# A change to a kernel

A Trainium2 kernel in raw Bass. Each change is traced through the code before it is run; then its result is given, and at the end why.

## The inputs

From the reference program:

~~~python
D_MODEL = 1024
BATCH = 1
SEQ = 256
DEPTH = 2
HEAD_DIM = 64
NSA_HEADS = 8
NSA_KV_HEADS = 2
NSA_GROUP = NSA_HEADS // NSA_KV_HEADS
MOBA_HEADS = 8
MIX_WIDTH = (NSA_HEADS + MOBA_HEADS) * HEAD_DIM
ROT_DIM = HEAD_DIM // 4
ROPE_THETA = 500000.0
CMP_LEN = 32
CMP_STRIDE = 16
CMP_HIDDEN = 256
SLC_BLOCK = 64
SLC_TOPN = 16
WINDOW = 512
MOBA_BLOCK = 256
MOBA_TOPK = 3
Q_BLOCK = 128
SLC_CHUNK = 128
MOBA_CHUNK = 32
D_FF = 2816
EPS = 1e-6
NEG = -1e30
FORCE_BONUS = 1e4
NSA_Q_COLS = NSA_HEADS * HEAD_DIM
NSA_KV_COLS = 3 * 2 * NSA_KV_HEADS * HEAD_DIM
NSA_GATE_COLS = NSA_HEADS * 3
MOBA_COLS = 3 * MOBA_HEADS * HEAD_DIM
IN_COLS = NSA_Q_COLS + NSA_KV_COLS + NSA_GATE_COLS + MOBA_COLS
A_HEADS = 8
IDX_HEADS = 4
IDX_DIM = 64
TOPK_MAX = 256
B_HEADS = 4
B_VDIM = 2 * HEAD_DIM
D_A = A_HEADS * HEAD_DIM
D_B = B_HEADS * B_VDIM
FFN_HIDDEN = -(-8 * D_MODEL // (3 * 256)) * 256
ROPE_THETA_2 = 10000.0
DENSE_Q_BLOCK = 128
SPARSE_Q_BLOCK = 32
POS_OFFSET_MAX = 4096
def setup_inputs(seed=0):
    out = dict(first_inputs(seed))
    for name, value in second_inputs(seed + 1).items():
        if name != "x":
            out[name + "_2"] = value
    return out
def setup_inputs(seed=0):
    import zlib
    import numpy as np
    out = dict(_drawn_inputs(seed))
    spreads = {}
    factors = {'pos_ck': 4.485,
     'norm_ffn2': 2.704,
     'a_q_norm_2': 8.0,
     'a_k_norm_2': 8.0,
     'idx_k_norm_2': 3.909,
     'b_q_norm_2': 6.398,
     'b_k_norm_2': 6.788,
     'b_subln_2': 3.718,
     'ffn_norm_2': 2.725}
    for name, (base, spread) in spreads.items():
        noise = np.random.default_rng([zlib.crc32(name.encode()), seed]).standard_normal(out[name].shape)
        drawn = base * np.exp(spread * noise) if base else spread * noise
        out[name] = __import__('jax').numpy.asarray(drawn.astype(out[name].dtype))
    for name, factor in factors.items():
        out[name] = (out[name] * factor).astype(out[name].dtype)
    return out
~~~

## The kernel

This version passes the check below. Parts that the changes do not touch are left out, as marked.

~~~python
import math
from contextlib import ExitStack
import concourse.bass as bass
from concourse import mybir
import numpy as np
ALU = mybir.AluOpType
ACT = mybir.ActivationFunctionType
AX = mybir.AxisListType
F32 = mybir.dt.float32
F32R = mybir.dt.float32r
I32 = mybir.dt.int32
P = 128
SEQ = 256
TT_ = SEQ // P
DM = 1024
KC = DM // P
DFF = 2816
FT = DFF // 256
DH = 64
DEPTH = 2
# ... lines 21 to 32 left out
U_UP, U_DOWN, U_OUT = 2 * FT, FT, 4
# ... lines 34 to 39 left out
P2_WIN = 0
# ... lines 41 to 44 left out
GAIN_FFN1, GAIN_MIX, GAIN_FFN2, GAIN_ATTN, GAIN_FFN, GAIN_FINAL = (2 * KC * k for k in range(6))
PAIRS1, PAIRS2 = 12, 8
TJ1, TJ2 = 11, 10
STAGES1, STAGES2 = 12, 14
# ... lines 49 to 67 left out
def build(nc, I, out):
    L = DEPTH
    with ExitStack() as ctx:
# ... lines 71 to 78 left out
        xn = sb("xn", [P, 2, DM])
        aT_hi = sb("aT_hi", [P, KC, SEQ], F32R)
        aT_lo = sb("aT_lo", [P, KC, SEQ], F32R)
# ... lines 82 to 112 left out
        ss = sb("ss", [P, 4])
# ... lines 114 to 140 left out
        row_gain = rg[:, :, :, :, :].rearrange("p a b c d -> p (a b c d)")[:, 0:DM]
# ... lines 142 to 152 left out
        pair_pT = (att[:, 1536:2304].rearrange("p (e n) -> p e n", e=2), xn[:, :, 0:384])
# ... lines 154 to 164 left out
        final_gain_loaded = sem("final_gain_loaded")
# ... lines 166 to 173 left out
        final_scaled = sem("final_scaled")
# ... lines 175 to 281 left out
        PARTS = ((0, 0), (0, 1), (1, 0), (1, 1))
        BANK1 = ((0, 1), (2, 3), (0, 1), (2, 3), (0, 1), (0, 1))
        STAGE_BANKS = (4, 5, 6, 7)
# ... lines 285 to 291 left out
        relu = xn[:, :, 0:384]
# ... lines 293 to 300 left out
        def _(sp):
            def load(st, p, pieces, it=0):
                sp.wait_ge(units_split, st.freed(p, it))
                assert len(pieces) == 2
                for dst, src in pieces:
                    sp.dma_start(dst, src).then_inc(loaded[st.slot(p)], 16)
# ... lines 307 to 312 left out
            def ffn_loads(st, l, p0, wg, up_off, wu, wd):
# ... lines 314 to 321 left out
                for t in range(3):
                    tile(t, p0 + 2 * t)
                with sp.Fori(0, 4) as it:
                    tile(it * 2 + 3, p0 + 6, it)
                    tile(it * 2 + 4, p0 + 8, it)
                for u in range(U_DOWN):
                    wide(st, l, p0 + U_UP + u, wd, 256 * u)
            def wide(st, l, p, w, r0):
                load(st, p, [(slot2(st, p)[:, c:c + 1, :], rows_of(w, l, r0 + P * c, 1, 0, DM)) for c in range(2)])
            def win_loads(st, l, p0, w, tiles):
                for n, (c0, m) in enumerate(tiles):
                    for j in range(2):
                        p = p0 + 2 * n + j
# ... lines 335 to 342 left out
            for name in ("norm_ffn1", "norm_mix", "norm_ffn2", "attn_norm_2", "ffn_norm_2"):
                sp.dma_start(gain_rows[at:at + L * KC, :], I[name].rearrange("l (c p) -> (l c) p", p=P))\
                    .then_inc(setup_loaded, 16)
                at += L * KC
            sp.dma_start(gain_rows[at:at + KC, :], I["norm_final"].rearrange("(c p) -> c p", p=P))\
# ... lines 348 to 350 left out
            for l in range(L):
# ... lines 352 to 379 left out
            sp.dma_start(row_gain, I["norm_final"].rearrange("(a n) -> a n", a=1).broadcast_to([P, DM]))\
                .then_inc(final_gain_loaded, 16)
            for l in range(L):
                st = stream2(l)
                sp.wait_ge(c_evac, 2 * L + 1)
                sp.wait_ge(par_free, l + 1)
                at = 0
                for name, m in (("a_q_norm_2", 64), ("a_k_norm_2", 64), ("idx_k_norm_2", 64), ("b_q_norm_2", 64),
                                ("b_k_norm_2", 64), ("b_subln_2", 128), ("diff_lambda_2", 256), ("lam_init", 2)):
                    src = I[name][bass.ds(l, 1)]
                    if name == "diff_lambda_2":
                        src = src.rearrange("a b c -> a (b c)")
                    sp.dma_start(par2[:, at:at + m], src.broadcast_to([P, m])).then_inc(params2_loaded, 16)
                    at += m
                win_loads(st, l, P2_WIN, I["w_in_2"], WIN2[:2])
# ... lines 395 to 397 left out
                win_loads(st, l, P2_WIN + 4, I["w_in_2"], WIN2[2:])
# ... lines 399 to 405 left out
            for i in range(2):
                sp.wait_ge(x_ready, 2 * (7 + 2 * L) + i + 1)
# ... lines 408 to 410 left out
        def _(pool):
# ... lines 412 to 427 left out
            for l in range(L):
# ... lines 429 to 464 left out
            for l in range(L):
                def rotate2(c0, n, tabs, scale=None):
# ... lines 467 to 472 left out
                    if scale is not None:
                        pool.wait_ge(head_sq, scale[1])
# ... lines 475 to 480 left out
                    if scale is not None:
                        pool.wait_ge(head_scale, scale[1])
                        for i in range(2):
                            nc.gpsimd.tensor_tensor(a[:, i], a[:, i], lanes(scale[0][:, i, :], DH), ALU.mult)
                        nc.gpsimd.drain()
                pool.wait_ge(final_scaled, 2)
# ... lines 487 to 505 left out
                yb = xn[:, :, 512:1024].rearrange("p i (h d) -> p i h d", d=P)
                pool.wait_ge(diff_evac, l * 4 + 4)
                for i in range(2):
                    nc.gpsimd.tensor_tensor(proj2[:, i, 2884:3396], xn[:, i, 512:1024], xn[:, i, 512:1024], ALU.mult)
# ... lines 510 to 521 left out
        def _(act):
            def split(st, p, it=0, m=None, c=4):
                s = st.slot(p)
                act.wait_ge(loaded[s], st.loads(p, it))
                act.wait_ge(units_used, st.freed(p, it))
                src, dst = raw[:, s, :], w_hi[:, s, :]
                if m is not None:
                    src, dst = (a.rearrange("p (c n) -> p c n", c=c)[:, :, 0:m] for a in (src, dst))
                nc.scalar.activation(dst, src, ACT.Copy).then_inc(units_hi, 1)
            def square(X, i, dump=xn, col=0):
                act.wait_ge(x_ready, X * 2 + (i + 1))
                nc.scalar.activation(dump[:, i, :], x[:, i, :], ACT.Square, accum_out=ss[:, col + i:col + i + 1])
# ... lines 534 to 536 left out
            def root(N, m=2):
                act.wait_ge(mean_sq, N + 1)
                nc.scalar.activation(rstd[:, 0:m], ss[:, 0:m], ACT.Sqrt).then_inc(roots, 1)
                act.wait_ge(rstd_ready, N + 1)
            def turned_in(st, S, gain, X, p, banks=STAGE_BANKS):
                stage(S, gain, PARTS[:2], banks=banks)
                square(X, 0)
                split(st, p + 2)
                stage(S, gain, PARTS[2:], first=2, banks=banks)
                square(X, 1)
                squared()
                split(st, p + 3)
            def stage(S, gain=None, parts=PARTS, first=0, banks=STAGE_BANKS):
                for n, (i, g) in enumerate(parts, first):
                    act.wait_ge(stage_T, S + (n + 1))
                    bank = ps[:, banks[2 * i + g], :].rearrange("p (c t) -> p c t", c=4)
                    tok = slice(P * i, P * i + P)
                    if gain is None:
                        o = nc.scalar.activation(aT_hi[:, 4 * g:4 * g + 4, tok], bank, ACT.Copy)
                    else:
                        for c in range(4):
                            o = nc.scalar.activation(aT_hi[:, 4 * g + c, tok], bank[:, c], ACT.Copy,
                                                     scale=gain_cols[:, gain + 4 * g + c:gain + 4 * g + c + 1])
                    o.then_inc(stage_hi, 1)
            def ffn(st, F, N, p0, nxt):
                def tile(t, pt, it=0, first=False):
                    if first:
                        root(N)
                    else:
                        for j in range(2):
                            split(st, pt + 2 + j, it)
                    act.wait_ge(units_used, st.used(pt + 1, it))
                    b = pt // 2 - p0 // 2
                    for i in range(2):
                        o = nc.scalar.activation(sil[:, b % 2, i], ps[:, 2 * (b % 2) + i, 0:256], ACT.Silu,
                                                 scale=rstd[:, i:i + 1])
                    o.then_inc(silu_done, 1)
                    if not first:
                        keep(t - 1, b + 1)
                def keep(t, b):
                    act.wait_ge(g_T, F * FT + t + 1)
                    nc.scalar.activation(gT_hi[:, bass.ds(t * 2, 2), :],
                                         ps[:, 4 + b % 2, :].rearrange("p (c n) -> p c n", c=2), ACT.Copy)\
                        .then_inc(gT_hi_done, 1)
                for t in range(3):
                    tile(t, p0 + 2 * t, first=(t == 0))
                with act.Fori(0, 4) as it:
                    tile(it * 2 + 3, p0 + 6, it)
                    tile(it * 2 + 4, p0 + 8, it)
                keep(FT - 1, FT - 1)
                for u in range(U_DOWN - 2):
                    split(st, p0 + U_UP + 2 + u)
                for args in nxt:
                    split(*args)
            def tj(T, k, dst, bank, sign=1.0):
                act.wait_ge(tj_done, T + k + 1)
                nc.scalar.activation(dst, ps[:, bank, 0:dst.shape[1] * SEQ]
                                     .rearrange("p (c n) -> p c n", n=SEQ), ACT.Copy, scale=sign).then_inc(tj_act, 1)
# ... lines 595 to 598 left out
            for l in range(L):
                st = stream1(l)
                after = stream1(l + 1) if l + 1 < L else stream2(0)
# ... lines 602 to 605 left out
                turned_in(st, l * STAGES1, GAIN_FFN1 + l * KC, l * 3, P1_FFN1)
                ffn(st, l * 2, l * 3, P1_FFN1, [(st, P1_WIN), (st, P1_WIN + 1)])
                turned_in(st, l * STAGES1 + 4, GAIN_MIX + l * KC, l * 3 + 1, P1_WIN)
                T, J, O = l * TJ1, l * PAIRS1, l * 4
                def evac(n):
                    c0, m = WIN1[n]
                    act.wait_ge(tile_half, l * 6 + (n + 1))
                    dst, src = proj1[:, 0, c0:c0 + m], ps[:, BANK1[n][0], 0:m]
                    if n == 1:
                        dst, src = paired(dst), src.rearrange("p (g r d) -> p g r d", g=2, d=DH)
                    nc.scalar.activation(dst, src, ACT.Copy, scale=rstd[:, 0:1]).then_inc(proj_act, 1)
                def item(k):
                    tj(T, k, tt1[:, ITEM1[k]:ITEM1[k] + 2, :], TBANK1[k], -1.0 if k in NEGATED1 else 1.0)
                def exps(k):
                    for e in range(2):
                        act.wait_ge(pair_masked, (J + k) * 4 + (2 * e + 2))
                        for i, (c, n) in enumerate(((0, P), (P, 2 * P))):
                            nc.scalar.activation(pair_p[:, k % 2, e, c:c + n], pair_p[:, k % 2, e, c:c + n], ACT.Exp,
                                                 bias=pair_max[:, k % 2, e, i:i + 1], scale=-1.0,
                                                 accum_out=pair_sums[:, k % 2, e, i:i + 1])
# ... lines 626 to 684 left out
                nc.scalar.activation(flat_cex, flat_csc, ACT.Exp, scale=DH ** -0.5).then_inc(c_exp, 1)
# ... lines 686 to 708 left out
                probs_turned(11)
                moba_hi(1)
                split(st, P1_FFN2)
                split(st, P1_FFN2 + 1)
                turned_in(st, l * STAGES1 + 8, GAIN_FFN2 + l * KC, l * 3 + 2, P1_FFN2, banks=STAGE_BANKS_FFN2)
                m = None if l + 1 < L else WIN2[0][1]
                ffn(st, l * 2 + 1, l * 3 + 2, P1_FFN2, [(after, 0, 0, m), (after, 1, 0, m)])
            for l in range(L):
                st = stream2(l)
                B = l * STAGES2 + STAGES1 * L
# ... lines 719 to 737 stand in the diff
                else:
                    turned_in(st, B, GAIN_ATTN + l * KC, l * 2 + 7, P2_WIN)
                    root(N)
                def win_split(n, j):
                    split(st, P2_WIN + 2 * n + j, 0, WIN2[n][1])
                def evac(n):
                    c0, m = WIN2[n]
                    act.wait_ge(tile_half, l * 11 + (12 + n + 1))
                    nc.scalar.activation(proj2[:, 0, c0:c0 + m], ps[:, BANK2[n][0], 0:m], ACT.Copy,
                                         scale=rstd[:, 0:1]).then_inc(proj_act, 1)
                    act.wait_ge(units_used, st.used(P2_WIN + 2 * n + 1))
                    nc.scalar.activation(proj2[:, 1, c0:c0 + m], ps[:, BANK2[n][1], 0:m], ACT.Copy,
                                         scale=rstd[:, 1:2]).then_inc(tile_done, 1)
                def head_squares(q):
                    n, c0, m0, _ = HEAD_NORMS[q]
                    nc.scalar.drain()
                    if q != 0:
                        nc.scalar.activation(squares2.rearrange("p (i n) -> p i n", i=2),
                                             proj2[:, :, c0:c0 + 512], ACT.Square).then_inc(head_sq, 1)
                    else:
                        for i in range(2):
                            nc.scalar.activation(squares2[:, 64 * i:64 * i + 64], proj2[:, i, c0:c0 + DH], ACT.Square,
                                                 accum_out=ms[:, m0 + i:m0 + i + 1])
# ... lines 761 to 769 left out
                def index_relu(h):
# ... lines 771 to 773 left out
                    nc.scalar.activation(relu[:, h % 2, :], ps[:, 4 + h % 2, 0:384], ACT.Relu, scale=DH ** -0.5)\
                        .then_inc(idx_relu, 1)
                def exps(k):
                    for e in range(2):
                        act.wait_ge(pair_masked, (J + k) * 4 + (2 * e + 2))
                        for i, (c, n) in enumerate(((0, P), (P, 2 * P))):
                            nc.scalar.activation(pair_p[:, k % 2, e, c:c + n], pair_p[:, k % 2, e, c:c + n], ACT.Exp,
                                                 bias=pair_max[:, k % 2, e, i:i + 1], scale=-1.0,
                                                 accum_out=pair_sums[:, k % 2, e, i:i + 1])
# ... lines 783 to 789 left out
                def diff_out(k):
                    act.wait_ge(pair_out, J + (k + 1))
                    nc.scalar.activation(xn[:, :, 512 + P * k:512 + P * k + P],
# ... lines 793 to 840 left out
                split(st, P2_WIN + 14)
# ... lines 842 to 846 left out
                split(st, P2_WIN + 15)
# ... lines 848 to 851 left out
                split(st, P2_WIN + 16)
# ... lines 853 to 855 left out
                split(st, P2_WIN + 17)
                exps(4)
                split(st, P2_WIN + 18)
                exps(5)
                split(st, P2_WIN + 19)
# ... lines 861 to 863 left out
                split(st, P2_WIN + 20)
                exps(7)
                sparse_hi(0)
                split(st, P2_WIN + 21)
# ... lines 868 to 877 left out
                stage(B + 4, parts=((0, 1), (1, 1)), banks=STAGE_BANKS_YB)
# ... lines 879 to 882 left out
                stage(B + 6, parts=((0, 0), (1, 0)), banks=STAGE_BANKS_UP)
                split(st, P2_OUT + 1)
                split(st, P2_OUT + 2)
                stage(B + 6, parts=((0, 1), (1, 1)), first=2, banks=STAGE_BANKS_UP)
# ... lines 887 to 889 left out
                turned_in(st, B + 10, GAIN_FFN + l * KC, l * 2 + 8, P2_FFN)
                after, m = stream2(l + 1), WIN2[0][1]
                ffn(st, l + 4, l * 2 + 7, P2_FFN, [(after, 0, 0, m), (after, 1, 0, m)] if l + 1 < L else [])
        @block.vector
        def _(dve):
            V = nc.vector
            def split(st, p, it=0, m=None, c=4):
                s = st.slot(p)
                dve.wait_ge(units_hi, st.index(p, it) + 1)
                a, h, o = raw[:, s, :], w_hi[:, s, :].bitcast(F32), w_lo[:, s, :]
                if m is not None:
                    a, h, o = (v.rearrange("p (c n) -> p c n", c=c)[:, :, 0:m] for v in (a, h, o))
                V.tensor_tensor(o, a, h, ALU.subtract).then_inc(units_split, 1)
            def norm(N):
                dve.wait_ge(squares, N + 1)
                V.tensor_scalar(ss[:, 0:2], ss[:, 0:2], 1.0 / DM, EPS, ALU.mult, ALU.add).then_inc(mean_sq, 1)
                dve.wait_ge(roots, N + 1)
                V.reciprocal(rstd[:, 0:2], rstd[:, 0:2]).then_inc(rstd_ready, 1)
                V.drain()
            def two_norms(N):
                dve.wait_ge(squares, N + 1)
                V.tensor_scalar(ss[:, 2:4], ss[:, 2:4], 1.0 / DM, EPS, ALU.mult, ALU.add)
                V.tensor_scalar(ss[:, 0:2], ss[:, 0:2], 1.0 / DM, None, ALU.mult)
                V.drain()
                V.scalar_tensor_tensor(ss[:, 0:2], ss[:, 2:4], EPS, ss[:, 0:2], ALU.mult, ALU.add).then_inc(mean_sq, 1)
                dve.wait_ge(roots, N + 1)
                V.reciprocal(rstd[:, 0:4], rstd[:, 0:4]).then_inc(rstd_ready, 1)
                V.drain()
            def stage(S, gain=None, parts=PARTS, first=0, banks=STAGE_BANKS):
                for n, (i, g) in enumerate(parts, first):
                    dve.wait_ge(stage_hi, S + (n + 1))
                    bank = ps[:, banks[2 * i + g], :].rearrange("p (c t) -> p c t", c=4)
                    tok = slice(P * i, P * i + P)
                    hi = aT_hi[:, 4 * g:4 * g + 4, tok].bitcast(F32)
                    if gain is None:
                        o = V.tensor_tensor(aT_lo[:, 4 * g:4 * g + 4, tok], bank, hi, ALU.subtract)
                    else:
                        for c in range(4):
                            o = V.scalar_tensor_tensor(aT_lo[:, 4 * g + c, tok], bank[:, c],
# ... lines 929 to 935 stand in the diff
                    else:
                        dve.wait_ge(units_used, st.used(p_last))
                    for n in range(2):
# ... lines 939 to 951 stand in the diff
                    else:
                        for j in range(2):
                            split(st, pt + 2 + j, it)
                    b = pt // 2 - p0 // 2
                    dve.wait_ge(silu_done, F * FT + t + 1)
                    for i in range(2):
                        o = V.scalar_tensor_tensor(gg[:, b % 2, i], ps[:, 2 * (b % 2) + i, 256:512],
                                                   rstd[:, i:i + 1], sil[:, b % 2, i], ALU.mult, ALU.mult)
                    o.then_inc(g_ready, 1)
                    if not first:
                        keep(t - 1, b + 1)
                def keep(t, b):
                    dve.wait_ge(gT_hi_done, F * FT + t + 1)
                    V.tensor_tensor(gT_lo[:, bass.ds(t * 2, 2), :],
                                    ps[:, 4 + b % 2, :].rearrange("p (c n) -> p c n", c=2),
                                    gT_hi[:, bass.ds(t * 2, 2), :].bitcast(F32), ALU.subtract).then_inc(gT_ready, 1)
                for t in range(3):
                    tile(t, p0 + 2 * t, first=(t == 0))
                with dve.Fori(0, 4) as it:
                    tile(it * 2 + 3, p0 + 6, it)
                    tile(it * 2 + 4, p0 + 8, it)
                keep(FT - 1, FT - 1)
                for u in range(U_DOWN - 2):
# ... lines 975 to 981 stand in the diff
                                sign, None, ALU.mult).then_inc(tj_dve, 1)
            dve.sem_inc(units_split, SLOTS)
            dve.sem_inc(par_free, 1)
            dve.sem_inc(c_evac, 1)
            C1 = 6.28125
            C2 = float(np.float32(np.round((2 * math.pi - C1) * 2.0 ** 19) / 2.0 ** 19))
            C3 = float(np.float32(2 * math.pi - C1 - C2))
            MAGIC = 12582912.0
            dve.wait_ge(rope_loaded, 32)
# ... lines 991 to 1019 left out
            V.tensor_tensor(gain_cols[:, GAIN_ATTN:GAIN_ATTN + KC], gain_cols[:, GAIN_ATTN:GAIN_ATTN + KC],
                            gain_cols[:, GAIN_FINAL:GAIN_FINAL + KC], ALU.mult).then_inc(gains_ready, 1)
            V.drain()
            dve.sem_inc(x_ready, 2)
            for l in range(L):
                st = stream1(l)
                after = stream1(l + 1) if l + 1 < L else stream2(0)
                if l == 0:
                    split(st, 0)
                    split(st, 1)
                    stage(0, GAIN_FFN1, PARTS[:2])
                turned_in(st, l * STAGES1, GAIN_FFN1 + l * KC, P1_FFN1)
                ffn(st, l * 2, l * 3, l * 3, P1_FFN1, [(st, P1_WIN), (st, P1_WIN + 1)],
                    S=l * STAGES1 + 4, gain=GAIN_MIX + l * KC)
                turned_in(st, l * STAGES1 + 4, GAIN_MIX + l * KC, P1_WIN)
                for t in (kflat_hi, kflat_lo, vflat_hi, vflat_lo):
                    V.memset(t[:, 480:578].bitcast(F32), 0.0)
                T, J, O = l * TJ1, l * PAIRS1, l * 4
                def evac(n):
                    c0, m = WIN1[n]
                    dve.wait_ge(units_used, st.used(win1_unit(n) + 1))
                    dst, src = proj1[:, 1, c0:c0 + m], ps[:, BANK1[n][1], 0:m]
                    if n == 1:
                        dst, src = paired(dst), src.rearrange("p (g r d) -> p g r d", g=2, d=DH)
                    V.tensor_scalar(dst, src, rstd[:, 1:2], None, ALU.mult).then_inc(proj_dve, 1)
                def item(k):
                    tj(T, k, tt1[:, ITEM1[k]:ITEM1[k] + 2, :], TBANK1[k], -1.0 if k in NEGATED1 else 1.0)
                def flatten(k):
                    dve.wait_ge(tj_done, T + k + 1)
                    src = ps[:, TBANK1[k], :].rearrange("p (g t) -> p g t", g=2)
                    for g in range(2):
                        for j in range(2):
                            q = slice(DH * j, DH * j + DH)
                            for half in range(2):
                                tok = src[q, g, 16 * half:16 * half + 240].rearrange("p (n c) -> p c n", c=16)
# ... lines 1055 to 1059 left out
                def masked(k):
# ... lines 1061 to 1064 left out
                    for e in range(2):
                        for i, (c, n) in enumerate(((0, P), (P, 2 * P))):
                            V.tensor_tensor_reduce(out=pair_p[:, k % 2, e, c:c + n], in0=ps[:, 4 + e, c:c + n],
                                                   in1=causal[:, c:c + n], scale=DH ** -0.5, scalar=3.0e38,
                                                   op0=ALU.add, op1=ALU.min, accum_out=pair_max[:, k % 2, e, i:i + 1])\
# ... lines 1070 to 1097 left out
                norm(l * 3 + 1)
# ... lines 1099 to 1212 left out
                probs_turned(10)
                probs(11)
                moba_lo(0)
                probs_turned(11)
                split(st, P1_OUT + 3)
                moba_lo(1)
                split(st, P1_FFN2)
                split(st, P1_FFN2 + 1)
                residual(st, l * 3 + 1, P1_OUT + U_OUT - 1, 1.0, S=l * STAGES1 + 8, gain=GAIN_FFN2 + l * KC,
                         src=OUT_BANKS1, banks=STAGE_BANKS_FFN2)
# ... lines 1223 to 1239 stand in the diff
                                ALU.mult)
                V.drain()
                V.tensor_reduce(lam[:, 0:2], score[:, 0:128].rearrange("p (a d) -> p a d", a=2), AX.X, ALU.add)\
                    .then_inc(lam_sums, 1)
                V.tensor_scalar(par2[:, 320:448], par2[:, 320:448], par2[:, 705:706], None, ALU.mult)
                W, T = l * 11, l * TJ2 + TJ1 * L
                J, O, A = l * PAIRS2 + PAIRS1 * L, l * 2 + 4 * L, l * 4 + (PAIRS1 * L - 4)
                def win_split(n, j):
                    split(st, P2_WIN + 2 * n + j, 0, WIN2[n][1])
                def gate(n, i):
# ... lines 1250 to 1252 left out
                    else:
                        dve.wait_ge(units_used, st.used(P2_WIN + 2 * n + 1))
# ... lines 1255 to 1289 left out
                def masked(k):
# ... lines 1291 to 1294 left out
                    for e in range(2):
                        for i, (c, n) in enumerate(((0, P), (P, 2 * P))):
                            V.tensor_tensor_reduce(out=pair_p[:, k % 2, e, c:c + n], in0=ps[:, 4 + e, c:c + n],
                                                   in1=(causal if k < 4 else score)[:, c:c + n], scale=DH ** -0.5,
                                                   scalar=3.0e38, op0=ALU.add, op1=ALU.min,
                                                   accum_out=pair_max[:, k % 2, e, i:i + 1]).then_inc(pair_masked, 1)
                def probs(k):
# ... lines 1302 to 1304 left out
                    for i, (c, n) in enumerate(((0, P), (P, 2 * P))):
                        p0, p1 = (pair_p[:, k % 2, e, c:c + n] for e in range(2))
# ... lines 1307 to 1309 left out
                        else:
                            V.tensor_scalar(p1, p1, f1, None, ALU.mult)
                            o = V.tensor_scalar(p0, p0, f0, None, ALU.mult)
                    if k < 4:
                        V.drain()
                        for i, (c, n) in enumerate(((0, P), (P, 2 * P))):
                            p0, p1 = (pair_p[:, k % 2, e, c:c + n] for e in range(2))
                            o = V.scalar_tensor_tensor(p0, p0, pair_factor[:, k % 2, 0, i:i + 1], p1, ALU.mult, ALU.add)
# ... lines 1318 to 1335 left out
                        gated(n, i, 0)
                def up_b(n):
                    dve.wait_ge(gates2_ready, l * 2 + 2)
                    for i in range(2):
                        if i == 0:
                            dve.wait_ge(up_half_done, l * 2 + (n + 1))
                        else:
                            dve.wait_ge(units_used, st.used(P2_UP + 2 * n + 1))
                        gb = gated(n, i, 1)
                        V.drain()
                        V.tensor_tensor(xn[:, i, 512 * n:512 * n + 512],
                                        proj2[:, i, GATES2 + 512 * n:GATES2 + 512 * n + 512], gb, ALU.add)\
                            .then_inc(xn_ready, 1)
                if l == 0:
                    two_norms(N)
                else:
                    norm(N)
                win_split(2, 0)
                head_sums(0)
                dve.wait_ge(tile_done, W + 1)
                V.tensor_scalar(iw[:, 0, :], proj2[:, 0, 1856:1860], 0.5, None, ALU.mult)
                V.tensor_scalar(iw[:, 1, :], proj2[:, 1, 1856:1860], 0.5, None, ALU.mult)
                head_scales(0)
                win_split(2, 1)
                dve.wait_ge(lam_exp, l + 1)
                V.tensor_tensor(lam[:, 2:3], lam[:, 1:2], lam[:, 0:1], ALU.subtract)
                V.drain()
                V.tensor_tensor(lam[:, 2:3], lam[:, 2:3], par2[:, 704:705], ALU.subtract)
                win_split(3, 0)
                head_sums(1)
# ... lines 1366 to 1393 left out
                split(st, P2_WIN + 14)
# ... lines 1395 to 1398 left out
                split(st, P2_WIN + 15)
# ... lines 1400 to 1403 left out
                split(st, P2_WIN + 16)
# ... lines 1405 to 1411 left out
                dve.wait_ge(rot_ready, l * 5 + (4 * L + 5))
                gate(7, 0)
                split(st, P2_WIN + 17)
# ... lines 1415 to 1417 left out
                split(st, P2_WIN + 18)
# ... lines 1419 to 1422 left out
                split(st, P2_WIN + 19)
# ... lines 1424 to 1432 left out
                split(st, P2_WIN + 20)
# ... lines 1434 to 1440 left out
                split(st, P2_WIN + 21)
# ... lines 1442 to 1447 left out
                stage(B + 4, parts=((0, 1), (1, 1)), banks=STAGE_BANKS_YB)
# ... lines 1449 to 1453 left out
                stage(B + 6, parts=((0, 0), (1, 0)), banks=STAGE_BANKS_UP)
# ... lines 1455 to 1458 left out
                stage(B + 6, parts=((0, 1), (1, 1)), first=2, banks=STAGE_BANKS_UP)
# ... lines 1460 to 1464 left out
                residual(st, l * 2 + 6, P2_OUT + U_OUT - 1, 1.0, S=B + 10, gain=GAIN_FFN + l * KC)
                turned_in(st, B + 10, GAIN_FFN + l * KC, P2_FFN)
                last = l + 1 == L
                after, m = stream2(l + 1), WIN2[0][1]
                ffn(st, l + 4, l * 2 + 7, l * 2 + 7, P2_FFN, [] if last else [(after, 0, 0, m), (after, 1, 0, m)],
                    scale=1.0, S=None if last else B + STAGES2, gain=None if last else GAIN_ATTN + (l + 1) * KC)
        @block.tensor
        def _(pe):
# ... lines 1473 to 1479 left out
            def turned(src, i, g, banks=STAGE_BANKS):
                for c in range(4):
                    o = nc.tensor.transpose(ps[:, banks[2 * i + g], P * c:P * c + P],
                                            src[:, i, P * (4 * g + c):P * (4 * g + c) + P], ident[:, :])
                o.then_inc(stage_T, 1)
            def stage(src, ready, n, i, banks=STAGE_BANKS):
                pe.wait_ge(ready, n * 2 + (i + 1))
                turned(src, i, 0, banks)
                turned(src, i, 1, banks)
            def second_half(src, ready, n, banks=STAGE_BANKS):
                return lambda j, k: stage(src, ready, n, 1, banks) if (j, k) == (0, 2) else None
            def full_k(st, S, pt, it, banks, m, beside=None, before=None, half=None):
                for j, i in ((0, 0), (0, 1), (1, 0), (1, 1)) if S is None else ((0, 0), (1, 0), (0, 1), (1, 1)):
# ... lines 1493 to 1497 left out
                    if S is not None:
                        pe.wait_ge(stage_ready, S + (1 + 2 * i + j))
                    for c in range(4):
                        k = 4 * j + c
                        o = three(ps[:, banks[i], 0:m], aT_hi[:, k, P * i:P * i + P], aT_lo[:, k, P * i:P * i + P],
                                  w_hi[:, st.slot(p), 512 * c:512 * c + m], w_lo[:, st.slot(p), 512 * c:512 * c + m],
                                  k == 0, k == KC - 1)
# ... lines 1505 to 1544 left out
            def ffn(st, F, S, p0, X, nxt=None, banks=STAGE_BANKS):
                def tile(t, pt, it=0, stat=None):
                    b = pt // 2 - p0 // 2
                    if stat is None or stat >= 2:
                        pe.wait_ge(g_ready, F * FT + t - 1)
                    full_k(st, S if stat == 0 else None, pt, it, (2 * (b % 2), 2 * (b % 2) + 1), 512,
                           second_half(x, x_ready, X, banks) if stat == 0 else None)
                def turn(t, b, stat=None):
                    pe.wait_ge(g_ready, F * FT + t + 1)
                    if stat is None or stat >= 2:
                        pe.wait_ge(gT_ready, F * FT + t - 1)
                    for c in range(2):
                        for i in range(2):
                            o = nc.tensor.transpose(ps[:, 4 + b % 2, SEQ * c + P * i:SEQ * c + P * i + P],
                                                    gg[:, b % 2, i, P * c:P * c + P], ident[:, :])
                    o.then_inc(g_T, 1)
                def both(t, pt, it=0, stat=None):
                    tile(t, pt, it, stat)
                    b = pt // 2 - p0 // 2
                    if stat is None or stat >= 1:
                        turn(t - 1, b + 1, None if stat is None else stat - 1)
                for t in range(3):
                    both(t, p0 + 2 * t, 0, t)
                with pe.Fori(0, 4) as it:
                    both(it * 2 + 3, p0 + 6, it)
                    both(it * 2 + 4, p0 + 8, it)
                for u in range(U_DOWN - 2):
                    pe.wait_ge(gT_ready, F * FT + u + 1)
                    wide(st, p0 + U_UP + u, u, gT_hi, gT_lo, 2 * u, order=(1, 0) if u == 0 else (0, 1),
                         between=(lambda: turn(FT - 1, FT - 1)) if u == 0 else None)
                wide_pair(st, p0 + U_UP + U_DOWN - 2, gT_hi, gT_lo, 2 * (U_DOWN - 2),
                          lambda i, d: pe.wait_ge(gT_ready, F * FT + (U_DOWN - 1 + d)) if i == 0 else None,
                          (lambda: stage(x, x_ready, nxt, 0)) if nxt is not None else None)
            def tjobs(T, ks, jobs, src, tbank=lambda k: 4 + k % 4):
                for k in ks:
                    for e, c0 in enumerate(jobs[k]):
                        for i in range(2):
# ... lines 1582 to 1585 left out
                            else:
                                block_in = src[:, i, c0:c0 + P]
# ... lines 1588 to 1594 left out
            for l in range(L):
                st = stream1(l)
                if l == 0:
                    stage(x, x_ready, 0, 0)
                ffn(st, l * 2, l * STAGES1, P1_FFN1, l * 3, l * 3 + 1)
                T, J, O, W = l * TJ1, l * PAIRS1, l * 4, l * 6
# ... lines 1601 to 1625 left out
                def pair_pv(k):
# ... lines 1627 to 1629 left out
                    first = k in (0, 4, 8, 10)
                    for t, (c, n) in enumerate(((0, 2 * P), (2 * P, P))):
                        for e in range(2):
                            o = M(ps[DH * e:DH * e + DH, bank, c0 + 2 * P - n:c0 + 2 * P],
                                  proj1[:, t, v0[e]:v0[e] + DH], pair_pT[k % 2][:, e, c:c + n],
                                  start=first and t == 0, stop=t == 1 and k >= 8, skip_group_check=True)
                    o.then_inc(pair_out, 1)
                def tile(n, beside=None, before=None):
                    full_k(st, l * STAGES1 + 4 if n == 0 else None, win1_unit(n), 0, BANK1[n], WIN1[n][1], beside, before,
                           half=tile_half)
                def beside_kv(j, k):
                    if (j, k) == (0, 2):
                        stage(x, x_ready, l * 3 + 1, 1)
# ... lines 1643 to 1780 left out
                def out_product(u, i, c):
                    p, k = P1_OUT + u, 4 * (u // 2) + c
                    return three(ps[:, OUT_BANKS1[i][u % 2], :], aT_hi[:, k, P * i:P * i + P], aT_lo[:, k, P * i:P * i + P],
                                 w_hi[:, st.slot(p), 512 * c:512 * c + 512], w_lo[:, st.slot(p), 512 * c:512 * c + 512],
                                 k == 0, k == KC - 1)
# ... lines 1786 to 1797 left out
                def out_last():
                    for u, i, b in ((2, 0, 0), (2, 1, 0), (3, 0, 0), (2, 0, 1), (3, 0, 1), (3, 1, 0), (2, 1, 1), (3, 1, 1)):
# ... lines 1800 to 1802 left out
                        for c in (2 * b, 2 * b + 1):
                            if (u, i, c) == (2, 1, 3):
                                stage(x, x_ready, l * 3 + 2, 0, STAGE_BANKS_FFN2)
# ... lines 1806 to 1838 left out
                ffn(st, l * 2 + 1, l * STAGES1 + 8, P1_FFN2, l * 3 + 2, l * 3 + 3, banks=STAGE_BANKS_FFN2)
            for l in range(L):
                st = stream2(l)
                T, W, A, D = l * TJ2 + TJ1 * L, l * 11, l * 5 + 10, l * 5 + 12
                B, J, O = l * STAGES2 + STAGES1 * L, l * PAIRS2 + PAIRS1 * L, l * 2 + 4 * L
                def rotated(q):
                    pe.wait_ge(rot_ready, l * 5 + (4 * L + q + 1))
# ... lines 1846 to 1882 left out
                def pair_turn(k):
# ... lines 1884 to 1886 left out
                    if k > 4:
                        pe.wait_ge(pair_T_dve, l * 4 + (PAIRS1 * L + k - 4))
# ... lines 1889 to 1902 left out
                def sparse_pv(k):
                    pe.wait_ge(pair_T_act, J + (k + 1))
                    pe.wait_ge(pair_T_dve, l * 4 + (PAIRS1 * L + k - 3))
# ... lines 1906 to 1994 left out
                first = second_half(x, x_ready, 6 if l == 0 else l * 2 + 7)
                by_tile = {2: beside_idx, 3: beside_aq, 4: beside_bv, 5: beside_ak, 6: beside_av,
                           7: beside_g0, 8: beside_g1, 9: beside_g2, 10: beside_g3}
                for n in range(11):
                    f = by_tile.get(n)
                    full_k(st, B if n == 0 else None, P2_WIN + 2 * n, 0, BANK2[n], WIN2[n][1],
                           first if n == 0 else (lambda j, k: f(8 * j + k)) if f else None, free_banks(n), half=tile_half)
# ... lines 2002 to 2019 left out
                def diff_ready(i, c):
                    if c == 0:
                        pe.wait_ge(stage_ready, B + (5 + i))
                def beside_a0(at):
                    if at == 2:
                        pe.wait_ge(yb_ready, l + 1)
                        pe.wait_ge(pair_T_act, J + 8)
                        pe.wait_ge(pair_T_dve, l * 4 + (PAIRS1 * L + 4))
                        for i in range(2):
                            turned(xn, i, 1, STAGE_BANKS_YB)
# ... lines 2030 to 2041 left out
                def second():
                    pe.wait_ge(xn_ready, l * 4 + 3)
                    turned(xn, 0, 1, STAGE_BANKS_UP)
                    pe.wait_ge(stage_ready, B + 8)
# ... lines 2046 to 2048 left out
                pe.wait_ge(stage_ready, B + 7)
# ... lines 2050 to 2052 left out
                wide_pair(st, P2_OUT + U_OUT - 2, aT_hi, aT_lo, 2 * (U_OUT - 2),
                          lambda i, d: pe.wait_ge(stage_ready, B + (9 + i)),
# ... lines 2055 to 2084 left out
~~~

## The check

Each version is built for the chip and then run in the instruction-level simulator with its race detector on. The run must end, and the outputs must be finite and agree with the reference within bounds. A version can fail by a data race, a semaphore race, a deadlock, NaN or inf, wrong values, a read of memory that it has not written, or a refusal by the build. The simulator fills memory that was never written with NaN and refuses most reads of bytes that still belong to an earlier tile.

## Change 1, to the kernel above

~~~diff
--- before.py
+++ after.py
@@ -719,19 +719,21 @@
                 N, W, T = l * 2 + 6, l * 11, l * TJ2 + TJ1 * L
                 J, O = l * PAIRS2 + PAIRS1 * L, l * 2 + 4 * L
                 if l == 0:
+                    def square_scaled(i):
+                        act.wait_ge(final_scaled, i + 1)
+                        nc.scalar.drain()
+                        nc.scalar.activation(junk[:, i, :], xn[:, i, :], ACT.Square, accum_out=ss[:, i:i + 1])
                     junk = att[:, 0:2 * DM].rearrange("p (i n) -> p i n", i=2)
                     stage(B, GAIN_ATTN, PARTS[:2])
                     square(6, 0, junk, 2)
+                    square_scaled(0)
+                    stage(B, GAIN_ATTN, PARTS[2:], first=2)
                     split(st, 2)
-                    stage(B, GAIN_ATTN, PARTS[2:], first=2)
                     square(6, 1, junk, 2)
-                    split(st, 3)
-                    nc.scalar.drain()
-                    for i in range(2):
-                        act.wait_ge(final_scaled, i + 1)
-                        nc.scalar.activation(junk[:, i, :], xn[:, i, :], ACT.Square, accum_out=ss[:, i:i + 1])
+                    square_scaled(1)
                     squared()
                     root(N, 4)
+                    split(st, 3)
                     for i in range(2):
                         nc.scalar.activation(x[:, i, :], xn[:, i, :], ACT.Copy, scale=rstd[:, 2 + i:3 + i])\
                             .then_inc(x_ready, 1)
@@ -929,7 +931,8 @@
                                                        gain_cols[:, gain + 4 * g + c:gain + 4 * g + c + 1], hi[:, c],
                                                        ALU.mult, ALU.subtract)
                     o.then_inc(stage_ready, 1)
-            def residual(st, R, p_last, scale, S=None, gain=None, src=((0, 1), (2, 3)), banks=STAGE_BANKS):
+            def residual(st, R, p_last, scale, S=None, gain=None, src=((0, 1), (2, 3)), banks=STAGE_BANKS,
+                         final=False):
                 for i in range(2):
                     if i == 0:
                         dve.wait_ge(down_done, R + 1)
@@ -939,13 +942,17 @@
                         xs = x[:, i, 512 * n:512 * n + 512]
                         o = V.scalar_tensor_tensor(xs, ps[:, src[i][n], :], scale, xs, ALU.mult, ALU.add)
                     o.then_inc(x_ready, 1)
+                    if final:
+                        V.drain()
+                        dve.wait_ge(final_gain_loaded, 16)
+                        V.tensor_tensor(xn[:, i, :], x[:, i, :], row_gain, ALU.mult).then_inc(final_scaled, 1)
                     if i == 0 and S is not None:
                         stage(S, gain, PARTS[:2], banks=banks)
             def turned_in(st, S, gain, p, banks=STAGE_BANKS):
                 split(st, p + 2)
                 stage(S, gain, PARTS[2:], first=2, banks=banks)
                 split(st, p + 3)
-            def ffn(st, F, R, N, p0, nxt, scale=0.5, S=None, gain=None):
+            def ffn(st, F, R, N, p0, nxt, scale=0.5, S=None, gain=None, final=False):
                 def tile(t, pt, it=0, first=False):
                     if first:
                         norm(N)
@@ -975,7 +982,7 @@
                     split(st, p0 + U_UP + 2 + u)
                 for args in nxt:
                     split(*args)
-                residual(st, R, p0 + U_UP + U_DOWN - 1, scale, S, gain)
+                residual(st, R, p0 + U_UP + U_DOWN - 1, scale, S, gain, final=final)
             def tj(T, k, dst, bank, sign=1.0):
                 dve.wait_ge(tj_done, T + k + 1)
                 V.tensor_scalar(dst, ps[:, bank, 0:dst.shape[1] * SEQ].rearrange("p (c n) -> p c n", n=SEQ),
@@ -1223,17 +1230,18 @@
                 turned_in(st, l * STAGES1 + 8, GAIN_FFN2 + l * KC, P1_FFN2, banks=STAGE_BANKS_FFN2)
                 m = None if l + 1 < L else WIN2[0][1]
                 ffn(st, l * 2 + 1, l * 3 + 2, l * 3 + 2, P1_FFN2, [(after, 0, 0, m), (after, 1, 0, m)],
-                    S=(l + 1) * STAGES1, gain=GAIN_FFN1 + (l + 1) * KC if l + 1 < L else GAIN_ATTN)
+                    S=(l + 1) * STAGES1, gain=GAIN_FFN1 + (l + 1) * KC if l + 1 < L else GAIN_ATTN,
+                    final=l + 1 == L)
             for l in range(L):
                 st = stream2(l)
                 B = l * STAGES2 + STAGES1 * L
                 N = l * 2 + 6
                 if l == 0:
-                    dve.wait_ge(final_gain_loaded, 16)
-                    V.drain()
-                    for i in range(2):
-                        V.tensor_tensor(xn[:, i, :], x[:, i, :], row_gain, ALU.mult).then_inc(final_scaled, 1)
-                turned_in(st, B, GAIN_ATTN + l * KC, P2_WIN)
+                    stage(B, GAIN_ATTN, PARTS[2:], first=2)
+                    split(st, 2)
+                    split(st, 3)
+                else:
+                    turned_in(st, B, GAIN_ATTN + l * KC, P2_WIN)
                 dve.wait_ge(params2_loaded, (l + 1) * 128)
                 dl = par2[:, 448:704].rearrange("p (a b d) -> p a b d", a=2, b=2)
                 V.tensor_tensor(score[:, 0:128].rearrange("p (a d) -> p a d", a=2), dl[:, :, 0, :], dl[:, :, 1, :],
~~~

### Trace

1. Hunks in order.
 - ACT, stream 2, l == 0: `square_scaled(i)` is defined (wait on `final_scaled`, a drain, Square of xn into junk, accumulating in ss[:, 0:2]). Order becomes stage first half, square(6,0), square_scaled(0), stage second half, split(2), square(6,1), square_scaled(1), squared(), root(N,4), split(3). It touches junk in att, ss, stage_hi, units_hi, squares, roots.
 - DVE `residual`: parameter `final`; after each `x_ready` increment it drains, waits for `final_gain_loaded`, writes xn[:, i] and increments `final_scaled`.
 - DVE `turned_in` is unchanged; `ffn` takes and passes `final`.
 - DVE stream 1: the second FFN of the last layer passes final=True.
 - DVE stream 2, l == 0: the xn block is removed; `turned_in` becomes stage second half, split(2), split(3).

2. Names and constants. L = 2, so stream 1 runs l = 0, 1, then B = 2 * 12 = 24 and N = 0 * 2 + 6 = 6 for stream 2, l = 0. The stage parts there use values 25 to 28. `final=l + 1 == L` is true only at l = 1, so `final_scaled` is incremented twice, to 1 and then 2, as before.

3. Removed block and its waits. It held `dve.wait_ge(final_gain_loaded, 16)` and a drain between the x write and the x read. Both reappear in `residual`, the drain first, and they run for each i. The drain separates `scalar_tensor_tensor` on x from the read of x by the multiply, which the Trainium skill's Vector engine page calls for: program order alone does not make a same-engine read after write safe. That is closed by `V.drain()`.

4. Can the earlier wait for `final_gain_loaded` hang? SP issues the row_gain DMA before the stream 2 `win_loads(..., WIN2[:2])`. The DVE ffn runs `for args in nxt: split(*args)` with (after, 0) and (after, 1) before calling `residual`. Those splits need units_hi from ACT, and ACT needs `loaded` for units whose DMAs SP issues after the row_gain DMA. So the DMA has been issued by the time `residual` starts, and the wait ends.

5. xn written earlier. Who may still touch xn? The ACT dump of squares in stream 1's last `turned_in` wrote xn (default dump=xn). DVE norm(5) waited on `squares` reaching 6 before this ffn's gates, so that write is ordered. The pair_pT view of xn is read by PE products that come before the FFN; `down_done` at R = 5 follows them on PE. The omitted lines may hold others, but no printed one conflicts.

6. First-half handshake. DVE residual i = 0: x_ready up, xn[:, 0], final_scaled = 1, then stage waits stage_hi 25, 26. ACT: stage waits stage_T 25, 26, which PE gives after x_ready (`stage(x, x_ready, nxt, 0)`). ACT then does square(6,0) on x_ready 13, and square_scaled(0) on final_scaled 1, already given before DVE's stage. No cycle here.

7. Second half. DVE residual i = 1 waits `units_used` for p_last, adds, raises x_ready to 14, writes xn[:, 1], raises final_scaled to 2. PE tile 0 of stream 2 runs unit 0 on token half 0 after stage_ready 25 and turns the second half at (0, 2). Units 0 and 1 are already split, so stage_T 27, 28 arrive. ACT stage gives stage_hi 27, 28, and DVE stage gives stage_ready 27, 28. Neither side needs unit 2 for this. The new order of stage and split(2) agrees on both engines.

8. Split order after that. Let i2 and i3 be st.index(2) and st.index(3). ACT split(2) makes units_hi = i2 + 1; DVE split(2) waits exactly `dve.wait_ge(units_hi, st.index(p, it) + 1)` and passes. DVE next issues split(3), which waits units_hi >= i3 + 1 = i2 + 2. Which ACT instruction gives that last increment? It is the `.then_inc(units_hi, 1)` of ACT split(st, 3).

9. Where is ACT split(3) now? It stands after `root(N, 4)`. Before it come square(6,1) (x_ready 14, given), square_scaled(1) (final_scaled 2, given), squared(), and then root: `act.wait_ge(mean_sq, N + 1)`, that is mean_sq >= 7, and after Sqrt `act.wait_ge(rstd_ready, N + 1)`.

10. Who raises mean_sq to 7? `norm` and `two_norms` increment it once each. Stream 1 runs norm for N = 0 to 5, giving 6: norm(0), norm(1), norm(2) in layer 0 and norm(3), norm(4), norm(5) in layer 1. The seventh is `two_norms(N)` with N = 6, in the printed branch `if l == 0: two_norms(N)`.

11. Where does two_norms(6) stand on DVE? At the start of the l loop DVE runs stage(B, ..., first=2), split(2), split(3), then the wait on params2_loaded, the lambda products, the definitions, and only then two_norms(6). So DVE reaches it only past split(3).

12. The cycle is then: DVE stands at the wait of split(3), units_hi >= i3 + 1. ACT stands at root, mean_sq >= 7. ACT's split(3) is behind root, and DVE's two_norms is behind split(3). Each engine's instruction stream is in order for waits, so neither passes.

13. Could another increment release it? The printed increments of units_hi are only in ACT `split`, and a cumulative count per unit leaves none to spare: the passing kernel pairs unit index + 1 with each DVE split. If an omitted line added one, DVE's split would read w_hi before it was written, so such a surplus would defeat the scheme. The initial `sem_inc` lines raise units_split, par_free, c_evac and x_ready, not units_hi. mean_sq has no printed extra increment either; with one, root would run ahead of every norm.

14. Was the old order free of this? ACT split(3) stood before squared() and root, so DVE split(3) was released without mean_sq. The move behind root is what ties the knot; DVE kept split(3) before two_norms.

15. Remaining places, briefly. The four ss columns: square(6, i, junk, 2) writes columns 2 and 3, square_scaled columns 0 and 1; all precede squared(), as before. junk[:, i] is written twice by ACT, with a drain between the writes inside square_scaled. Operands of the xn multiply are three SBUF tensors of 1024 fp32, the same as in the removed block. No space changes.

16. Weighing. Steps 3 to 7 show the xn and final-gain moves ordered. Steps 8 to 13 show a two-engine cycle independent of timing: ACT in root(6, 4) against DVE in split(3). PE later needs unit 3 too and stops behind it. No race or wrong value on the printed lines is certain before this point, so a deadlock is forecast as the first failure.

Verdict before the run: it deadlocks (chance of passing: 3 in 100).

### Result

The version deadlocked.

~~~text
DeadlockException: Deadlock detected!
simulate(): machine quiescent with 45 timeline(s) still parked — deadlock:
  core 0 I-10541: parked on SemWait { wait: SyncWait { sync_type: semaphore, id: 105, ant_name: Some("units_split"), wait_mode: sem_ge_imm, wait_value: Some(180), wait_reg: None }, receive_overhead_ns: 29 }
  core 0 I-
~~~

## Trying a fix

Steps 8 to 12 found it: ACT's `split(st, 3)` stands behind `root(N, 4)`. The cut message shows an unnamed waiter parked for `units_split` 180; that count rises in DVE's `split`, which is stuck. ACT's split must precede root; there, DVE's order stands.

~~~diff
--- before.py
+++ after.py
@@ -733,6 +733,6 @@
                     square_scaled(1)
                     squared()
+                    split(st, 3)
                     root(N, 4)
-                    split(st, 3)
                     for i in range(2):
                         nc.scalar.activation(x[:, i, :], xn[:, i, :], ACT.Copy, scale=rstd[:, 2 + i:3 + i])\
~~~

ACT gives the `units_hi` increment for unit 3 before it waits for `mean_sq` 7, so DVE passes its split and reaches `two_norms(6)`, whose `squares` count has already been given. Each count keeps its total. What remains is a race hidden by the hang: xn is now written inside `residual`, and left-out lines may still use it or the att bytes of junk. The printed orderings cover both, so a pass is likely. Chance of passing: 88 in 100.

The patched version passed the check.

The pass confirms that the cycle was the fault that stopped the run; the patched version was not run on a chip. The patch cures it and keeps the change except for one line: unit 3's split no longer waits until after root. Running `two_norms(6)` ahead of DVE's `split(st, 3)` should also break the cycle. The forecast's "The printed orderings cover both" goes too far: other users of att and xn may stand in left-out lines. Its "What remains is a race hidden by the hang" names only a risk: the race detector found none in the patched version.

## Why change 1 failed

The rule comes from the code: two in-order engines stop on every schedule when each waits for an increment that stands behind the other's wait. Before the change ACT's `split(st, 3)` stood ahead of `squared()` and `root(N, 4)`, so DVE could reach its norm.

A chip would hang as well (not run): the Trainium skill's page on debugging hangs lists an unsatisfiable set of semaphore waits as a usual cause.

The trace in hindsight. The forecast was right. Step 12 decided it, on the order found in steps 8 to 11.

Step 5 rested partly on left-out lines for other users of xn, and step 13 on the absence of a further increment in them. The deadlock and the passing patch settle the doubt of step 13. The patched version keeps the moved xn multiply and the early `final_gain_loaded` wait, so the simulator found no fault in what steps 3 to 7 hold ordered.

To carry over. When a semaphore-paired call such as `split` is moved past another handshake on one engine, list both engines' waits and increments in order and check that the partner engine issues its side of that handshake before it waits for the moved call.
